# A change to a kernel

A Trainium2 kernel in Tile. Each change is traced through the code before it is run; then its result is given, and at the end why.

## The inputs

From the reference program:

~~~python
D_MODEL = 1024
BATCH = 1
SEQ = 512
DEPTH = 2
GRID_W = 64
CTX_LEN = 256
N_MIXERS = 2
NORM_EPS = 1e-6
FFN_HIDDEN = -(-8 * D_MODEL // (3 * 256)) * 256
LRU_WIDTH = D_MODEL
LRU_BLOCK = 256
LRU_BLOCKS = LRU_WIDTH // LRU_BLOCK
CONV_W = 4
CONV_LEFT = 1
RG_C = 8.0
MLA_HEADS = 8
Q_LORA = 384
KV_LORA = 256
QK_NOPE = 128
QK_ROPE = 64
V_HEAD = 128
SM_SCALE = (QK_NOPE + QK_ROPE) ** -0.5
Q_BLOCK = 128
ROPE_THETA = 10000.0
kernel_name = 'hybrid_rglru_mla_prefix_dit'
_drawn_inputs = setup_inputs
def setup_inputs(seed: int = 0) -> dict:
    key = jax.random.key(seed)
    ks = jax.random.split(key, 24)
    f32 = jnp.float32
    n_lru = (DEPTH + 1) // 2
    n_mla = DEPTH // 2
    r = LRU_WIDTH
    def nrm(k, shape, fan_in):
        return jax.random.normal(k, shape, f32) * fan_in ** -0.5
    def gain(k, shape):
        return 1.0 + 0.05 * jax.random.normal(k, shape, f32)
    a0 = jax.random.uniform(ks[14], (n_lru, 2, r), f32, 0.9, 0.999)
    s = a0 ** (1.0 / RG_C)
    lam = jnp.log(s) - jnp.log1p(-s)
    return {
        'x': jax.random.normal(ks[0], (BATCH, SEQ, D_MODEL), f32),
        'c': jax.random.normal(ks[1], (BATCH, D_MODEL), f32),
        'ctx': jax.random.normal(ks[2], (BATCH, CTX_LEN, D_MODEL), f32),
        'c_ctx': jax.random.normal(ks[3], (D_MODEL,), f32),
        'ada_w': nrm(ks[4], (DEPTH, D_MODEL, 6 * D_MODEL), D_MODEL),
        'ada_b': 0.01 * jax.random.normal(ks[5], (DEPTH, 6 * D_MODEL), f32),
        'norm_mix_g': gain(ks[6], (DEPTH, D_MODEL)),
        'norm_ffn_g': gain(ks[7], (DEPTH, D_MODEL)),
        'ffn_w_in': nrm(ks[8], (DEPTH, D_MODEL, 2 * FFN_HIDDEN), D_MODEL),
        'ffn_w_out': nrm(ks[9], (DEPTH, FFN_HIDDEN, D_MODEL), FFN_HIDDEN),
        'lru_w_in': nrm(ks[10], (n_lru, D_MODEL, 2 * r), D_MODEL),
        'lru_conv_w': nrm(ks[11], (n_lru, CONV_W, r), CONV_W),
        'lru_conv_b': 0.01 * jax.random.normal(ks[12], (n_lru, r), f32),
        'lru_gate_w': nrm(ks[13], (n_lru, 2, 2, LRU_BLOCKS, LRU_BLOCK, LRU_BLOCK), LRU_BLOCK),
        'lru_gate_b': 0.01 * jax.random.normal(ks[15], (n_lru, 2, 2, r), f32),
        'lru_lambda': lam,
        'lru_w_out': nrm(ks[16], (n_lru, r, D_MODEL), r),
        'mla_w_in': nrm(ks[17], (n_mla, D_MODEL, Q_LORA + KV_LORA + QK_ROPE), D_MODEL),
        'mla_q_norm_g': gain(ks[18], (n_mla, Q_LORA)),
        'mla_kv_norm_g': gain(ks[19], (n_mla, KV_LORA)),
        'mla_w_uq': nrm(ks[20], (n_mla, Q_LORA, MLA_HEADS * (QK_NOPE + QK_ROPE)), Q_LORA),
        'mla_w_ukv': nrm(ks[21], (n_mla, KV_LORA, MLA_HEADS * (QK_NOPE + V_HEAD)), KV_LORA),
        'mla_w_o': nrm(ks[22], (n_mla, MLA_HEADS * V_HEAD, D_MODEL), MLA_HEADS * V_HEAD),
        'final_norm_g': gain(ks[23], (D_MODEL,)),
    }
def setup_inputs(seed=0):
    import zlib
    import numpy as np
    out = dict(_drawn_inputs(seed))
    spreads = {}
    factors = {'norm_ffn_g': 2.865,
     'lru_conv_b': 2.921,
     'lru_gate_b': 8.0,
     'mla_q_norm_g': 8.0,
     'mla_kv_norm_g': 8.0}
    for name, (base, spread) in spreads.items():
        noise = np.random.default_rng([zlib.crc32(name.encode()), seed]).standard_normal(out[name].shape)
        drawn = base * np.exp(spread * noise) if base else spread * noise
        out[name] = jnp.asarray(drawn.astype(out[name].dtype))
    for name, factor in factors.items():
        out[name] = (out[name] * factor).astype(out[name].dtype)
    return out
~~~

## The kernel

This version passes the check below. Parts that the changes do not touch are left out, as marked.

~~~python
import math
from contextlib import ExitStack
import concourse.bass as bass
import concourse.tile as tile
from concourse import mybir
from concourse.masks import make_identity
from concourse._compat import with_exitstack
F32 = mybir.dt.float32
F32R = mybir.dt.float32r
AF = mybir.ActivationFunctionType
ALU = mybir.AluOpType
AX = mybir.AxisListType
P = 128
D = 1024
KT = D // P
SEQ = 512
CTX = 256
T = SEQ + CTX
NT = T // P
HID = 2816
EPS = 1e-6
HEADS = 8
NOPE = 128
ROPE = 64
SM_SCALE = (NOPE + ROPE) ** -0.5
LAT = slice(0, SEQ)
CTXS = slice(SEQ, T)
PARTS = (LAT, CTXS)
NB_W = 4
NB_RAW = 2
NB_ADA = 2
class Stream:
    def __init__(self, nc, raw_pool, w_pool):
        self.nc, self.raw_pool, self.w_pool = nc, raw_pool, w_pool
        self.loads, self.units = [], []
        self.loaded = self.split = self.base = 0
        self.raw, self.tiles, self.freed, self.pending = {}, {}, set(), []
    def load(self, cols, emit):
        self.loads.append([cols, emit, 0])
        return len(self.loads) - 1
    def unit(self, load, n, pieces):
        self.units.append((load, n, pieces))
        self.loads[load][2] += 1
        return len(self.units) - 1
    def fill(self):
        while self.loaded < len(self.loads) and self.loaded < min(self.raw, default=self.loaded) + NB_RAW:
            cols, emit, _ = self.loads[self.loaded]
            t = self.raw_pool.tile([P, 2048], F32, name=f"raw{self.loaded}", tag="raw")
            emit(t)
            self.raw[self.loaded] = t
            self.loaded += 1
    def advance(self, limit=1 << 30):
        nc = self.nc
        self.flush()
        while self.split < min(len(self.units), self.base + NB_W, limit):
# ... lines 56 to 58 left out
            hi = self.w_pool.tile([P, 1024], F32R, name=f"wh{i}", tag="wh")
            lo = self.w_pool.tile([P, 1024], F32R, name=f"wl{i}", tag="wl")
# ... lines 61 to 67 left out
    def _low(self, i):
        load, n, pieces = self.units[i]
        raw, (hi, lo) = self.raw[load], self.tiles[i]
        for dst, src in pieces:
            self.nc.vector.tensor_tensor(dst(lo), src(raw), dst(hi).bitcast(F32), op=ALU.subtract)
        self.loads[load][2] -= 1
        if self.loads[load][2] == 0:
            del self.raw[load]
            self.fill()
    def flush(self):
        while self.pending:
            self._low(self.pending.pop(0))
    def get(self, i):
        if i in self.pending:
            self.flush()
        return self.tiles[i]
    def done(self, i):
        self.freed.add(i)
        while self.base in self.freed:
            self.freed.discard(self.base)
            del self.tiles[self.base]
            self.base += 1
        self.advance()
HOOK = None
@with_exitstack
def kernel_body(ctx, tc, x, c, ctx_in, c_ctx, ada_w, ada_b, norm_mix_g, norm_ffn_g, ffn_w_in,
# ... lines 94 to 98 left out
    def hook(name, ap):
        if HOOK is not None:
            HOOK(nc, name, ap)
    const = ctx.enter_context(tc.tile_pool(name="const", bufs=1))
    raw_pool = ctx.enter_context(tc.tile_pool(name="raw", bufs=NB_RAW))
    w_pool = ctx.enter_context(tc.tile_pool(name="w", bufs=NB_W))
    big = ctx.enter_context(tc.tile_pool(name="big", bufs=1))
    tmp = ctx.enter_context(tc.tile_pool(name="tmp", bufs=2))
    hstack, adastack = ExitStack(), ExitStack()
    hpool = hstack.enter_context(tc.tile_pool(name="h0", bufs=1, side="right"))
    hh = hpool.tile([P, KT, T], F32R, name="hh0")
    hl = hpool.tile([P, KT, T], F32R, name="hl0")
    ada_pool = adastack.enter_context(tc.tile_pool(name="ada", bufs=NB_ADA, side="right"))
    psm = ctx.enter_context(tc.tile_pool(name="psm", bufs=3, space=bass.MemoryType.PSUM))
    psa = ctx.enter_context(tc.tile_pool(name="psa", bufs=1, space=bass.MemoryType.PSUM))
    psx = ctx.enter_context(tc.tile_pool(name="psx", bufs=1, space=bass.MemoryType.PSUM))
    def ps_main(name):
        return psm.tile([P, 1024], F32, name=name, tag="main")
    def ps_aux(name):
        return psx.tile([P, 512], F32, name=name, tag="aux")
    ident = const.tile([P, P], F32, name="ident")
    make_identity(nc, ident)
    ones = const.tile([P, P], F32, name="ones")
# ... lines 122 to 124 left out
    xpool = xload.enter_context(tc.tile_pool(name="xload", bufs=1))
    rows_c = xpool.tile([16, P], F32, name="rows_c")
    rows_b = xpool.tile([P, P], F32, name="rows_b")
    rows_d = xpool.tile([101, P], F32, name="rows_d")
    nc.scalar.dma_start(rows_c[0:8, :], c.rearrange("o (k p) -> (o k) p", p=P))
    nc.scalar.dma_start(rows_c[8:16, :], c_ctx.rearrange("(k p) -> k p", p=P))
    xtok = xpool.tile([P, NT, D], F32, name="xtok")
# ... lines 132 to 135 left out
    NQ, QK = 4, 2
    ada0_tiles = {}
    def ada0_load(q):
        for kq in range(KT // QK):
            t = xpool.tile([P, QK, 2, 256], F32, name=f"ada0_{q}_{kq}", tag="ada0", bufs=8)
            for ch in range(2):
                c0 = ch * D + q * 256
                nc.sync.dma_start(t[:, :, ch, :], ada_w[0, kq * QK * P:(kq + 1) * QK * P, c0:c0 + 256]
                                  .rearrange("(k p) n -> p k n", p=P))
            ada0_tiles[q, kq] = t
# ... lines 146 to 148 left out
    def ada_fill():
        while ada_state["loaded"] < len(adas) and ada_state["loaded"] < ada_state["used"] + NB_ADA:
            i = ada_state["loaded"]
            l, ch, k = adas[i]
            t = ada_pool.tile([P, 1024], F32, name=f"ada{i}", tag="ada")
            nc.gpsimd.dma_start(t, ada_w[l, k * P:(k + 1) * P, ch * D:(ch + 1) * D])
            ada_tiles[i] = t
            ada_state["loaded"] += 1
# ... lines 157 to 159 left out
    for lo_, hi_, src in (
        (0, 8, final_norm_g.rearrange("(r p) -> r p", p=P)),
        (8, 40, lru_conv_w.rearrange("o w (r p) -> (o w r) p", p=P)),
        (40, 48, lru_conv_b.rearrange("o (r p) -> (o r) p", p=P)),
        (48, 80, lru_gate_b.rearrange("o d g (r p) -> (o d g r) p", p=P)),
        (80, 96, lru_lambda.rearrange("o d (r p) -> (o d r) p", p=P)),
# ... lines 166 to 170 left out
    def flat(t):
        return t[:, :]
    def std_units(w, col0, ncols, row0=0, kt=KT, ucols=P):
        ln = st.load(kt * ncols, lambda t: nc.sync.dma_start(
            t[:, :kt * ncols].rearrange("p (k n) -> p k n", k=kt),
            w[row0:row0 + kt * P, col0:col0 + ncols].rearrange("(k p) n -> p k n", p=P)))
        ids = []
        for u in range(ncols // ucols):
            dst = lambda t: t[:, :kt * ucols].rearrange("p (k n) -> p k n", k=kt)
            src = lambda t, u=u: t[:, :kt * ncols].rearrange("p (k n) -> p k n", k=kt)[
                :, :, u * ucols:(u + 1) * ucols]
            ids.append(st.unit(ln, kt * ucols, [(dst, src)]))
        return ids
    u_units, gate_units = [None] * 4, [[None] * 2 for _ in range(4)]
    g_units, lo_units = [[None] * 2 for _ in range(4)], [[None] * 2 for _ in range(4)]
    def lru_out_unit(n, half):
        return std_units(lru_w_out[0], half * 512, 512, row0=n * 256, kt=2, ucols=512)[0]
    def lru_gate_unit(n, d):
        def emit(t):
            for g in range(2):
                nc.sync.dma_start(t[:, g * 512:(g + 1) * 512].rearrange("p (k n) -> p k n", k=2),
                                  lru_gate_w[0, d, g, n].rearrange("(k p) n -> p k n", p=P))
        return st.unit(st.load(1024, emit), 1024, [(flat, lambda t: t[:, :1024])])
    STEPS = (
# ... lines 195 to 218 left out
    HPH = (8, 8, 6)
# ... lines 220 to 268 left out
    def wo_units(half):
        ids = []
        for q in range(2):
            ids += std_units(mla_w_o[0], q * 512, 512, row0=half * 512, kt=4, ucols=256)
        return ids
    add_mla()
    add_ffn(1)
    cols_b = const.tile([P, P], F32, name="cols_b")
    cols_d = const.tile([P, 101], F32, name="cols_d")
    csil = const.tile([P, KT, 32], F32, name="csil")
    dve.memset(csil, 0.0)
    srow = xpool.tile([16, P], F32, name="srow")
# ... lines 281 to 285 left out
    mod = const.tile([P, 2, 6, 2, KT], F32, name="mod")
    gm = const.tile([P, 4, 2, KT], F32, name="gm")
# ... lines 288 to 293 left out
    def ada0_step(q, kq):
        if kq == 0:
            ada_ps["q"] = psa.tile([P, 512], F32, name=f"psada0{q}", tag="ada")
        ps = ada_ps["q"]
        t = ada0_tiles.pop((q, kq)).rearrange("p k c n -> p k (c n)")
        for k2 in range(QK):
            k = kq * QK + k2
            for j in range(4):
                pe.matmul(ps[32 * j:32 * j + 32, :P], csil[:, k, :], t[:, k2, j * P:(j + 1) * P],
                          start=k == 0, stop=k == KT - 1)
    def ada0_evac(q):
        sb = tmp.tile([P, 256], F32, name=f"ada0sb{q}", tag="adasb", bufs=1)
        act.activation(sb[:, :P], ada_ps["q"][:, :P], AF.Copy)
        px = ps_aux(f"ada0x{q}")
        pe.transpose(px[:, :P], sb[:, :P], ident)
        pv = px[:, :P].rearrange("p (h j r) -> p h j r", h=2, j=2)
        for v in range(2):
            for ch in range(2):
                dve.tensor_tensor(mod[:, 0, ch, v, 2 * q:2 * q + 2], pv[:, ch, :, v],
                                  adab(0, ch)[:, 2 * q:2 * q + 2], op=ALU.add)
            dve.scalar_tensor_tensor(gm[:, 0, v, 2 * q:2 * q + 2], mod[:, 0, 1, v, 2 * q:2 * q + 2], 1.0,
                                     gcol(0)[:, 2 * q:2 * q + 2], op0=ALU.add, op1=ALU.mult)
    def ada_evac():
        if ada_state["evac"] is None:
            return
        i, l, ch, sb = ada_state["evac"]
        ada_state["evac"] = None
# ... lines 321 to 324 left out
        for v in range(2):
            dve.tensor_tensor(mod[:, l, ch, v, :].rearrange("p (j c) -> p j c", j=4), pv[:, :, :, v],
                              adab(l, ch).rearrange("p (j c) -> p j c", j=4), op=ALU.add)
        if ch in (1, 4):
            w = l + (2 if ch == 4 else 0)
            for v in range(2):
                dve.scalar_tensor_tensor(gm[:, w, v, :], mod[:, l, ch, v, :], 1.0, gcol(w),
                                         op0=ALU.add, op1=ALU.mult)
    def ada_step(n=1):
        for _ in range(n):
            ada_evac()
            i = ada_state["used"]
            if i >= len(adas):
                return
            ada_fill()
            l, ch, k = adas[i]
            if k == 0:
                ada_ps[0] = psa.tile([P, 512], F32, name=f"psada{i}", tag="ada")
            ps = ada_ps[0]
            t = ada_tiles.pop(i)
            for j in range(4):
                pe.matmul(ps[32 * j:32 * j + 32, :256], csil[:, k, :], t[:, j * 256:(j + 1) * 256],
# ... lines 347 to 349 left out
            if k == KT - 1:
                sb = tmp.tile([P, 256], F32, name=f"adasb{i}", tag="adasb", bufs=1)
                act.activation(sb, ps[:, :256], AF.Copy)
                ada_state["evac"] = (i, l, ch, sb)
    def ada_until(l, ch):
        n = (l * 6 + ch - 1) * KT - ada_state["used"]
        if n > 0:
            ada_step(n)
        if n >= 0:
            ada_evac()
    xT = big.tile([P, KT, T], F32, name="xT")
    ss6 = const.tile([P, NT], F32, name="ss6")
    junk = hh.rearrange("p k t -> p (k t)")
    for t in range(NT):
        act.activation(junk[:, t * D:(t + 1) * D], xtok[:, t, :], AF.Square, accum_out=ss6[:, t:t + 1])
    for rows, n, cols in ((rows_b, 128, cols_b), (rows_d, 101, cols_d)):
        pt = ps_aux(f"pt_{n}")
# ... lines 367 to 370 left out
    CTXG, LATG = (1, CTXS), (0, LAT)
    HALF0, HALF1 = (0, slice(0, 256)), (0, slice(256, SEQ))
    rst = const.tile([P, NT], F32, name="rst")
    acc = big.tile([P, T], F32, name="acc")
    def tiles_of(s):
        return range(s.start // P, s.stop // P)
    def rstd(ss, dst, n):
        dve.tensor_scalar(dst, ss, 1.0 / n, EPS, op0=ALU.mult, op1=ALU.add)
        act.activation(dst, dst, AF.Sqrt)
        dve.reciprocal(dst, dst)
    def col_rstd(sq, s, n, name):
        px = ps_aux(f"cst_{name}")
        r = tiles_of(s)
        for i, t in enumerate(r):
            pe.matmul(px[:, i:i + 1], sq[:, t * P:(t + 1) * P], ones[:, 0:1], start=True, stop=True)
        rstd(px[:, :len(r)], rst[:, r[0]:r[-1] + 1], n)
    def bcast(s, name, R, off):
        for i, t in enumerate(tiles_of(s)):
            dg = tmp.tile([P, P], F32, name=f"dg_{name}{t}", tag="dg")
            dve.tensor_scalar(dg, ident, rst[:, t:t + 1], None, op0=ALU.mult)
            pe.matmul(R[:, off + i * P:off + (i + 1) * P], ones, dg, start=True, stop=True)
    def norm_tile(k, w, l, ch, R, roff, group, hh, hl):
        v, s = group
        n = s.stop - s.start
        t = tmp.tile([P, T], F32, name=f"nt{w}_{k}_{s.start}", tag="nt")
        dve.scalar_tensor_tensor(t[:, :n], xT[:, k, s], gm[:, w, v, k:k + 1], R[:, roff:roff + n],
                                 op0=ALU.mult, op1=ALU.mult)
        act.activation(hh[:, k, s], t[:, :n], AF.Identity, bias=mod[:, l, ch, v, k:k + 1])
        return lambda: dve.scalar_tensor_tensor(
            hl[:, k, s], t[:, :n], mod[:, l, ch, v, k:k + 1], hh[:, k, s].bitcast(F32),
            op0=ALU.add, op1=ALU.subtract)
    class Norm:
        def __init__(self, w, l, ch, group, hh, hl, name):
            self.a = (w, l, ch)
            self.group, self.h, self.name = group, (hh, hl), name
        def stats(self):
            flush_acc()
            col_rstd(acc, self.group[1], D, self.name)
        def spread(self):
            self.R = ps_aux(f"R_{self.name}")
            bcast(self.group[1], self.name, self.R, 0)
        def tiles(self, k0, k1):
            low = None
            for k in range(k0, k1):
                nxt = norm_tile(k, *self.a, self.R, 0, self.group, *self.h)
                if low:
                    low()
                low = nxt
            if low:
                low()
    def boundary(last_group, na):
        n = len(last_group)
        i0, i1 = (0, 1) if n == 4 else (n // 4, n // 2)
        per = -(-KT // (n - i1 - 1)) if n - i1 > 1 else KT
# ... lines 425 to 436 left out
    def entry(units, na, nb):
        hh, hl = na.h
        def mm(j, k, g):
            u, ps, off, _ = units[j]
            wh, wl = st.get(u)
            mm3(ps, wk(wh, k), wk(wl, k), hh[:, k], hl[:, k], [g[1]], k == 0, k == KT - 1, off)
        ja = [j for j in range(len(units)) if units[j][3]]
        for n, j in enumerate(ja):
            for k in range(KT):
# ... lines 446 to 451 left out
        for k in range(KT + 1):
            if k < KT:
                low[k] = norm_tile(k, *nb.a, nb.R, 0, nb.group, hh, hl)
            if k:
                low[k - 1]()
                for j in range(len(units)):
                    mm(j, k - 1, nb.group)
    accs = []
    def flush_acc():
        while accs:
            accs.pop(0)()
    def residual(m, ps, l, ch, group, stat):
        v, s = group
        dve.scalar_tensor_tensor(xT[:, m, s], ps[:, s], mod[:, l, ch, v, m:m + 1], xT[:, m, s],
                                 op0=ALU.mult, op1=ALU.add)
        flush_acc()
        if stat:
            if m == 0:
                act.activation(acc[:, s], xT[:, m, s], AF.Square)
            else:
                sq = tmp.tile([P, T], F32, name=f"sq{l}{ch}{m}{s.start}", tag="nt")
                act.activation(sq[:, s], xT[:, m, s], AF.Square)
                accs.append(lambda: dve.tensor_tensor(acc[:, s], acc[:, s], sq[:, s], op=ALU.add))
    def mm3(ps, wh, wl, xh, xl, parts, first, last, off=0):
        for i, (a, b) in enumerate(((wh, xh), (wh, xl), (wl, xh))):
            for s in parts:
                pe.matmul(ps[:, off + s.start:off + s.stop], a, b[:, s],
                          start=first and i == 0, stop=last and i == 2)
    def wk(t, k, n=P):
        return t[:, k * n:(k + 1) * n]
    def prod(ps, unit, xh, xl, parts, kt=KT, off=0, at=None):
        wh, wl = st.get(unit)
        for k in range(kt):
            if at and k in at:
                at[k]()
            mm3(ps, wk(wh, k), wk(wl, k), xh[:, k], xl[:, k], parts, k == 0, k == kt - 1, off)
    SL = [LAT, CTXS]
    def xtr(k):
        ps = ps_main(f"xtr{k}")
        for t in range(NT):
            pe.transpose(ps[:, t * P:(t + 1) * P], xtok[:, t, k * P:(k + 1) * P], ident)
        if k % 2:
            act.activation(xT[:, k, :], ps[:, :T], AF.Copy)
        else:
            dve.tensor_copy(xT[:, k, :], ps[:, :T])
# ... lines 497 to 500 left out
    R0 = ps_main("R0")
    bcast(slice(0, T), "m0", R0, 0)
    Rs = acc
    act.activation(Rs, R0[:, :T], AF.Copy)
    for k in range(5, KT):
        xtr(k)
    p0 = [ps_main(f"p0_{i}") for i in range(3)]
    first3 = [u_units[0][0], u_units[0][1], g_units[0][0]]
    NKQ = KT // QK
    def first_mm(k, i):
        wh, wl = st.get(first3[i])
        mm3(p0[i], wk(wh, k), wk(wl, k), hh[:, k], hl[:, k], SL, k == 0, k == KT - 1)
    for kq in range(NKQ):
        ada0_step(0, kq)
# ... lines 515 to 517 left out
    for q in range(NQ):
        for k in (2 * q, 2 * q + 1):
            lows = [norm_tile(k, 0, 0, 0, Rs, g[1].start, g, hh, hl) for g in (LATG, CTXG)]
            for low in lows:
                low()
# ... lines 523 to 536 left out
    sp = const.tile([P, 16], F32, name="sp")
    lam = cols_d[:, 80:96]
    t1 = const.tile([P, 16], F32, name="t1")
    t2 = const.tile([P, 16], F32, name="t2")
    t3 = const.tile([P, 16], F32, name="t3")
    dve.tensor_scalar(t1, lam, -1.0, None, op0=ALU.mult)
    dve.tensor_tensor(t2, lam, t1, op=ALU.min)
    act.activation(t2, t2, AF.Exp)
    dve.tensor_scalar(t3, t2, 2.0, None, op0=ALU.add)
    dve.reciprocal(t3, t3)
    dve.tensor_tensor(t2, t2, t3, op=ALU.mult)
    dve.tensor_tensor(t3, t2, t2, op=ALU.mult)
    dve.tensor_scalar(sp, t3, 1.0 / 17, 1.0 / 15, op0=ALU.mult, op1=ALU.add)
    for kk in (13, 11, 9, 7, 5, 3, 1):
        dve.tensor_tensor(sp, sp, t3, op=ALU.mult)
        dve.tensor_scalar(sp, sp, 1.0 / kk, None, op0=ALU.add)
    dve.tensor_tensor(sp, sp, t2, op=ALU.mult)
    dve.tensor_scalar(t1, t1, 0.0, None, op0=ALU.max)
    dve.scalar_tensor_tensor(sp, sp, 2.0, t1, op0=ALU.mult, op1=ALU.add)
    m4 = const.tile([P, 16], F32, name="m4")
    p4 = const.tile([P, 16], F32, name="p4")
    m8 = const.tile([P, 16], F32, name="m8")
# ... lines 559 to 561 left out
    gbh = const.tile([P, 32], F32, name="gbh")
# ... lines 563 to 566 left out
    lp = lru.enter_context(tc.tile_pool(name="lru", bufs=1))
    lt = lambda nm, tag, bufs, dt=F32, sh=T: lp.tile([P, sh] if isinstance(sh, int) else sh, dt,
                                                     name=nm, tag=tag, bufs=bufs)
    def conv(k, ps, uh, ul, kk):
        y = lt(f"yc{k}", "yc", 2)
        act.activation(y, ps[:, :T], AF.Identity, scale=convw(1, k), bias=convb(k))
        for a, b in ((0, SEQ), (SEQ, T)):
            for tap, o in ((0, -1), (2, 1), (3, 2)):
                s0, s1 = max(a, a - o), min(b, b - o)
                dve.scalar_tensor_tensor(y[:, s0:s1], ps[:, s0 + o:s1 + o], convw(tap, k), y[:, s0:s1],
                                         op0=ALU.mult, op1=ALU.add)
        act.activation(uh[:, kk, :], y, AF.Copy)
        dve.tensor_tensor(ul[:, kk, :], y, uh[:, kk, :].bitcast(F32), op=ALU.subtract)
        return y
    def lru_out(n, m, mt, group, stat=False):
        wh, wl = st.get(lo_units[n][m // 4])
        ps = ps_main(f"lo{n}_{m}")
        groups = (LATG, CTXG) if group is None else (group,)
        for k in range(2):
            o = k * 512 + (m % 4) * P
            mm3(ps, wh[:, o:o + P], wl[:, o:o + P], mt[0][:, k], mt[1][:, k],
                [g[1] for g in groups], k == 0, k == 1)
        for g in groups:
            residual(m, ps, 0, 2, g, stat)
    gs = {}
    def gates1(n, d, kk, uh, ul):
        wh, wl = st.get(gate_units[n][d])
        gs["t", d, kk] = tt = []
        for g in range(2):
# ... lines 596 to 600 left out
            gi = (d * 2 + g) * 8 + 2 * n + kk
            act.activation(th, ps[:, :T], AF.Tanh, scale=0.5, bias=gbh[:, gi:gi + 1])
            tt.append(th)
        if kk == 1:
            st.done(gate_units[n][d])
    def gates2(n, d, kk, y):
        tr, ti = gs["t", d, kk]
        ci = d * 8 + 2 * n + kk
        cs = slice(ci, ci + 1)
        a = tmp.tile([P, T], F32, name=f"a{n}{d}{kk}", tag="nt")
        b = lt(f"b{n}{d}{kk}", "b", 3)
        gs["ab", d, kk] = (a, b)
        act.activation(b, tr, AF.Exp, scale=m8[:, cs], bias=m8[:, cs])
        act.activation(a, tr, AF.Exp, scale=m4[:, cs], bias=m4[:, cs])
        act.activation(tr, tr, AF.Tanh, scale=p4[:, cs], bias=p4[:, cs])
        dve.scalar_tensor_tensor(ti, ti, 1.0, y, op0=ALU.add, op1=ALU.mult)
        dve.scalar_tensor_tensor(b, b, 1.0, tr, op0=ALU.add, op1=ALU.mult)
    def gates3(n, d, kk):
        a, b = gs["ab", d, kk]
        ti = gs["t", d, kk][1]
        act.activation(b, b, AF.Sqrt, scale=0.25)
        dve.tensor_tensor(b, b, ti, op=ALU.mult)
        if d == 0:
            dve.tensor_tensor_scan(b[:, CTXS], a[:, CTXS], b[:, CTXS], 0.0, op0=ALU.mult, op1=ALU.add)
            dve.tensor_tensor_scan(b[:, LAT], a[:, LAT], b[:, LAT], b[:, T - 1:T],
                                   op0=ALU.mult, op1=ALU.add)
        else:
            dve.tensor_tensor_scan(b[:, ::-1], a[:, ::-1], b[:, ::-1], 0.0, op0=ALU.mult, op1=ALU.add)
            f = gs["ab", 0, kk][1]
            dve.tensor_tensor(f, f, b, op=ALU.add)
            dve.tensor_tensor(gel[n, kk], f, gel[n, kk], op=ALU.mult)
    gel = {}
    def gelu_of(n, kk, ps):
        ge = lt(f"gel{n}_{kk}", "gel", 4)
        act.activation(ge, ps[:, :T], AF.Gelu_apprx_tanh)
        gel[n, kk] = ge
        st.done(g_units[n][kk])
        ada_step()
    def g_unit(n, kk):
        ps = ps_main(f"g{n}_{kk}")
        prod(ps, g_units[n][kk], hh, hl, SL)
        gelu_of(n, kk, ps)
    def out_part(n, half, part, mt):
        ada_until(0, 2)
        for m in range(half * 4 + part * 2, half * 4 + part * 2 + 2):
            lru_out(n, m, mt, None)
        if part == 1:
            st.done(lo_units[n][half])
            ada_step()
    prev = None
    for n in range(4):
# ... lines 652 to 656 left out
        for kk in range(2):
            if n == 0:
                ps = p0[kk]
            else:
                ps = ps_main(f"u{n}_{kk}")
                prod(ps, u_units[n][kk], hh, hl, SL)
            yc.append(conv(2 * n + kk, ps, uh, ul, kk))
            st.done(u_units[n][kk])
            if n:
# ... lines 666 to 681 left out
        for kk in range(2):
            act.activation(mt[0][:, kk, :], gel[n, kk], AF.Copy)
            dve.tensor_tensor(mt[1][:, kk, :], gel[n, kk], mt[0][:, kk, :].bitcast(F32), op=ALU.subtract)
        prev = mt
    ada_until(0, 4)
    for m in range(KT):
        lru_out(3, m, mt, CTXG, True)
    na = Norm(2, 0, 3, CTXG, hh, hl, "f0a")
    nb = Norm(2, 0, 3, LATG, hh, hl, "f0b")
    def last_lru(m):
        lru_out(3, m, mt, LATG, True)
        if m % 4 == 3:
            st.done(lo_units[3][m // 4])
# ... lines 695 to 697 left out
    def ffn(l, na, nb, nxt):
        ga, gb = na.group, nb.group
        sl = [LAT, CTXS] if l == 0 else [LAT]
        n = T if l == 0 else SEQ
        hh, hl = na.h
        with ExitStack() as es:
            fp = es.enter_context(tc.tile_pool(name=f"ffn{l}", bufs=1))
            def pair_ps(nm):
                if l == 0:
                    return ps_main(nm + "g"), ps_main(nm + "u"), 0
                t = ps_main(nm)
                return t, t, SEQ
            for ph, (ins, outs) in enumerate(ffn_units[l]):
                nh = len(ins)
                ah = fp.tile([P, 8, T], F32R, name=f"ah{l}{ph}", tag="ah")
                al = fp.tile([P, 8, T], F32R, name=f"al{l}{ph}", tag="al")
                made = {}
                if ph == 0:
                    u = []
                    for j in range(2):
                        made[j] = [None, None, 0]
                        for i in range(2):
# ... lines 720 to 727 left out
                            made[j][i], made[j][2] = ps, off
                            u.append((ins[j][i], ps, off, True))
                    entry(u, na, nb)
                for j, (gu, uu) in enumerate(ins):
                    pg, pu, off = made.get(j, (None, None, 0))
                    if pg is None:
                        pg, pu, off = pair_ps(f"f{l}{ph}{j}")
                        prod(pg, gu, hh, hl, sl)
                        ada_step()
                        prod(pu, uu, hh, hl, sl, off=off)
                    elif pu is None:
                        pu = ps_main(f"f{l}{j}1")
                        prod(pu, uu, hh, hl, sl)
                    sg = fp.tile([P, T], F32, name=f"sg{l}{ph}{j}", tag="sg", bufs=2)
                    act.activation(sg[:, :n], pg[:, :n], AF.Silu)
                    dve.tensor_tensor(sg[:, :n], sg[:, :n], pu[:, off:off + n], op=ALU.mult)
                    act.activation(ah[:, j, :n], sg[:, :n], AF.Copy)
                    dve.tensor_tensor(al[:, j, :n], sg[:, :n], ah[:, j, :n].bitcast(F32), op=ALU.subtract)
                    st.done(gu)
                    st.done(uu)
                    ada_step()
                if ph == 0:
                    ada_until(l, 5)
                lastp = ph == len(ffn_units[l]) - 1
                def out_tile(m, groups, done):
                    ps = ps_main(f"fo{l}{ph}{m}")
                    prod(ps, outs[m], ah, al, [g[1] for g in groups], kt=nh)
                    for g in groups:
                        residual(m, ps, l, 5, g, lastp)
                    if done:
                        st.done(outs[m])
                        ada_step()
                both = (gb, ga) if l == 0 else (LATG,)
                for m in range(4 if lastp else KT):
                    out_tile(m, both, True)
                if lastp:
                    if l == 0:
                        ada_until(1, 5)
                    for m in range(4, KT):
                        out_tile(m, (ga,), False)
                    boundary([lambda m=m: out_tile(m, (gb,), True) for m in range(4, KT)], nxt)
    na1 = Norm(1, 1, 0, CTXG, hh, hl, "m1a")
    nb1 = Norm(1, 1, 0, LATG, hh, hl, "m1b")
    ffn(0, na, nb, na1)
    adastack.close()
    hook("x_l0", xT)
    def mla_mix():
        es = ExitStack()
        mp = es.enter_context(tc.tile_pool(name="mla", bufs=1))
        cosb = mp.tile([P, SEQ], F32, name="cosb")
        sinb = mp.tile([P, SEQ], F32, name="sinb")
        nc.scalar.dma_start(cosb, rope_cos)
        nc.scalar.dma_start(sinb, rope_sin)
        kvh = mp.tile([P, 2, T], F32R, name="kvh")
        kvl = mp.tile([P, 2, T], F32R, name="kvl")
        cqh = mp.tile([P, 3, SEQ], F32R, name="cqh")
        cql = mp.tile([P, 3, SEQ], F32R, name="cql")
        ka = mp.tile([P, T], F32R, name="ka")
        kb = mp.tile([P, T], F32R, name="kb")
        es1 = ExitStack()
        m1 = es1.enter_context(tc.tile_pool(name="mla1", bufs=1))
        ckv = m1.tile([P, 2, T], F32, name="ckv")
        cq = m1.tile([P, 3, SEQ], F32, name="cq")
        akv = m1.tile([P, T], F32, name="akv")
        aq = m1.tile([P, SEQ], F32, name="aq")
        def evac_sq(dst, ps, n, accd, first):
            act.activation(dst, ps[:, :n], AF.Copy)
            if first:
                act.activation(accd, ps[:, :n], AF.Square)
            else:
                sq = tmp.tile([P, T], F32, name=f"sqm{n}", tag="nt")
                act.activation(sq[:, :n], ps[:, :n], AF.Square)
                dve.tensor_tensor(accd, accd, sq[:, :n], op=ALU.add)
        def norm_lat(src, accd, dh, dl, kt, n, g0, name, Rp):
            for k in range(kt):
                t = tmp.tile([P, T], F32, name=f"nl{name}{k}", tag="nt")
                dve.scalar_tensor_tensor(t[:, :n], src[:, k, :], cols_d[:, g0 + k:g0 + k + 1], Rp[:, :n],
                                         op0=ALU.mult, op1=ALU.mult)
                act.activation(dh[:, k, :], t[:, :n], AF.Copy)
                dve.tensor_tensor(dl[:, k, :], t[:, :n], dh[:, k, :].bitcast(F32), op=ALU.subtract)
        pA, pB, pC = ps_main("ckv1"), ps_main("ckv0"), ps_main("cq2")
        entry([(mla["ckv1"], pA, 0, True), (mla["ckv0"], pB, 0, True), (mla["cq"][2], pC, 0, False)],
              na1, nb1)
        evac_sq(ckv[:, 1, :], pA, T, akv, True)
        evac_sq(ckv[:, 0, :], pB, T, akv, False)
        st.done(mla["ckv1"])
        st.done(mla["ckv0"])
        swap = [(i + 16) % 32 for i in range(32)]
        def rope(xs, sh):
            dve.stream_shuffle(sh, xs, swap)
            dve.tensor_tensor(sh, sh, sinb, op=ALU.mult)
            dve.tensor_tensor(xs, xs, cosb, op=ALU.mult)
            dve.tensor_tensor(xs, xs, sh, op=ALU.add)
        def cq_unit(k, at):
            ps = ps_main(f"cq{k}")
            prod(ps, mla["cq"][k], hh, hl, [LAT], at=at)
            evac_sq(cq[:, k, :], ps, SEQ, aq, False)
            st.done(mla["cq"][k])
        def kv_norm():
            Rkv = ps_main("Rkv")
            bcast(slice(0, T), "kv", Rkv, 0)
            norm_lat(ckv, akv, kvh, kvl, 2, T, 99, "kv", Rkv)
        def cq_norm():
            Rq = ps_aux("Rq")
            bcast(LAT, "cq", Rq, 0)
            norm_lat(cq, aq, cqh, cql, 3, SEQ, 96, "cq", Rq)
        evac_sq(cq[:, 2, :], pC, SEQ, aq, True)
        st.done(mla["cq"][2])
        cq_unit(0, {6: lambda: col_rstd(akv, slice(0, T), 256, "kv")})
        cq_unit(1, {4: kv_norm})
        ps = ps_main("kr")
        prod(ps, mla["kr"], hh, hl, SL, at={2: lambda: col_rstd(aq, LAT, 384, "cq"), 6: cq_norm})
        kro = m1.tile([P, T], F32, name="kro")
        ksh = m1.tile([P, SEQ], F32, name="ksh")
        act.activation(kro, ps[:, :T], AF.Copy)
        st.done(mla["kr"])
        rope(kro[:, LAT], ksh)
        act.activation(ka, kro, AF.Copy)
        dve.tensor_tensor(kb, kro, ka.bitcast(F32), op=ALU.subtract)
        hstack.close()
        es1.close()
        op = es.enter_context(tc.tile_pool(name="headout", bufs=1))
        es2 = ExitStack()
        hp = es2.enter_context(tc.tile_pool(name="heads", bufs=1))
        vt = {}
        kt_ = {}
        qt = {}
        ot = {}
        def v_part(p, g):
            wh, wl = st.get(mla["ukv"][p])
            wv = lambda w, k: w.rearrange("p (k h s n) -> p k h s n", k=2, h=2, s=2)[:, k, :, 1, :]
            tiles = range(4) if g == 0 else range(4, 6)
            vt[p, g] = [hp.tile([P, len(tiles), 256], F32R, name=f"v{s}{p}{g}", tag=f"v{s}{g}",
                                bufs=2 - g) for s in "hl"]
            vh, vl = vt[p, g]
            ps = ps_main(f"v{p}{g}")
            for i, t in enumerate(tiles):
                ts = slice(t * P, (t + 1) * P)
                o = ps[:, i * 256:(i + 1) * 256]
                for k in range(2):
                    pe.matmul(o, kvh[:, k, ts], wv(wh, k), start=k == 0, stop=False)
                    pe.matmul(o, kvl[:, k, ts], wv(wh, k), start=False, stop=False)
                    pe.matmul(o, kvh[:, k, ts], wv(wl, k), start=False, stop=k == 1)
            split_ps(vh, vl, ps[:, :len(tiles) * 256].rearrange("p (t n) -> p t n", n=256))
        def split_ps(dh, dl, ps):
            act.activation(dh, ps, AF.Copy)
            dve.tensor_tensor(dl, ps, dh.bitcast(F32), op=ALU.subtract)
        def k_part(h):
            p, i = divmod(h, 2)
            wh, wl = st.get(mla["ukv"][p])
            ps = ps_main(f"k{h}")
            for k in range(2):
                o = k * 512 + i * 256
                mm3(ps, wh[:, o:o + P], wl[:, o:o + P], kvh[:, k], kvl[:, k], SL, k == 0, k == 1)
            kt_[h] = (hp.tile([P, T], F32R, name=f"kh{h}", tag="kh", bufs=2),
                      hp.tile([P, T], F32R, name=f"kl{h}", tag="kl", bufs=2))
            split_ps(*kt_[h], ps[:, :T])
            if i == 1:
                st.done(mla["ukv"][p])
        def q_part(h):
            p, i = divmod(h, 2)
            wh, wl = st.get(mla["uqn"][p])
            ps = ps_main(f"q{h}")
            for k in range(3):
                o = k * 256 + i * P
                mm3(ps, wh[:, o:o + P], wl[:, o:o + P], cqh[:, k], cql[:, k], [LAT], k == 0, k == 2)
            qt[h] = (hp.tile([P, SEQ], F32R, name=f"qh{h}", tag="qh", bufs=2),
                     hp.tile([P, SEQ], F32R, name=f"ql{h}", tag="ql", bufs=2))
            split_ps(*qt[h], ps[:, :SEQ])
            if i == 1:
                st.done(mla["uqn"][p])
        qr = {}
        def qr_part(p):
            wh, wl = st.get(mla["uqr"][p])
            ps = ps_main(f"qr{p}")
            for k in range(3):
                mm3(ps, wk(wh, k), wk(wl, k), cqh[:, k], cql[:, k], [LAT], k == 0, k == 2)
            st.done(mla["uqr"][p])
            xs = tmp.tile([P, T], F32, name=f"qx{p}", tag="nt")
            sh = tmp.tile([P, T], F32, name=f"qs{p}", tag="nt")
            act.activation(xs[:, :SEQ], ps[:, :SEQ], AF.Copy)
            rope(xs[:, :SEQ], sh[:, :SEQ])
            for i in range(2):
                h = 2 * p + i
                r = slice(64 * i, 64 * i + 64)
                q = hp.tile([P, SEQ], F32R, name=f"qa{h}", tag="qa", bufs=3)
                act.activation(q[0:64, :], xs[r, :SEQ], AF.Copy)
                qr[h] = q
                s2 = sh[r, :SEQ]
                act.activation(s2.bitcast(F32R), xs[r, :SEQ], AF.Copy)
                dve.tensor_tensor(q[64:128, :], xs[r, :SEQ], s2, op=ALU.subtract)
        KC = ((0, 384, 0), (384, 768, 512))
        small = const.tile([P, 3, 8], F32, name="small")
        def scores(h, qb, i):
            qs = slice(qb * P, (qb + 1) * P)
            (kh, kl), (qh, ql), q = kt_[h], qt[h], qr[h]
            ps = ps_main(f"s{h}{qb}")
            prs = ((qh[:, qs], kh), (qh[:, qs], kl), (ql[:, qs], kh), (q[:, qs], ka),
                   (q[0:64, qs], kb[0:64]))
            for j, (a, b) in enumerate(prs):
                for k0, k1, o in KC:
                    pe.matmul(ps[:, o:o + 384], a, b[:, k0:k1], start=j == 0, stop=j == 4)
            sv = ps.rearrange("p (b n) -> p b n", b=2)[:, :, 0:384]
            sm = small[:, 0, i % 8:i % 8 + 1]
            sr = small[:, 1, i % 8:i % 8 + 1]
            pr = hp.tile([P, 2, 384], F32, name=f"p{h}{qb}", tag="pr", bufs=2)
            dve.tensor_reduce(sm, sv, axis=AX.XY, op=ALU.max)
            dve.tensor_scalar(sm, sm, -SM_SCALE, None, op0=ALU.mult)
            act.activation(pr, sv, AF.Exp, scale=SM_SCALE, bias=sm, accum_out=sr)
            dve.reciprocal(sr, sr)
            dve.tensor_scalar(pr, pr, sr, None, op0=ALU.mult)
            return pr
        pth = {}
        def trans(h, qb, pr):
            if qb % 2 == 0:
                pth[0] = (hp.tile([P, NT, 256], F32R, name=f"pth{h}{qb}", tag="pth", bufs=1),
                          hp.tile([P, NT, 256], F32R, name=f"ptl{h}{qb}", tag="ptl", bufs=1))
            ph_, pl_ = pth[0]
            ps = ps_main(f"t{h}{qb}")
            for kb_ in range(NT):
                pe.transpose(ps[:, kb_ * P:(kb_ + 1) * P],
                             pr[:, kb_ // 3, (kb_ % 3) * P:(kb_ % 3 + 1) * P], ident)
            o = (qb % 2) * P
            pv = ps[:, :T].rearrange("p (t n) -> p t n", n=P)
            split_ps(ph_[:, :, o:o + P], pl_[:, :, o:o + P], pv)
        def pv_part(h, half, px):
            p, i = divmod(h, 2)
            ph_, pl_ = px
            ps = ps_aux(f"o{h}{half}")
            hs_ = slice(i * P, (i + 1) * P)
            for t in range(NT):
                vh, vl = vt[p, t // 4]
                for j, (a, b) in enumerate(((vh, ph_), (vh, pl_), (vl, ph_))):
                    pe.matmul(ps[:, :256], a[:, t % 4, hs_], b[:, t, :], start=t == 0 and j == 0,
                              stop=t == NT - 1 and j == 2)
            if half == 0:
                ot[h] = (op.tile([P, SEQ], F32R, name=f"oh{h}", tag="oh", bufs=4),
                         op.tile([P, SEQ], F32R, name=f"ol{h}", tag="ol", bufs=4))
            qs = slice(half * 256, half * 256 + 256)
            split_ps(ot[h][0][:, qs], ot[h][1][:, qs], ps[:, :256])
        def wo_tile(half, m, groups, done):
            u = mla["wo"][half][m // 2]
            wh, wl = st.get(u)
            ps = ps_main(f"wo{half}{m}")
            for k in range(4):
                o = k * 256 + (m % 2) * P
                oh, ol = ot[half * 4 + k]
                mm3(ps, wh[:, o:o + P], wl[:, o:o + P], oh, ol, [g[1] for g in groups], k == 0, k == 3)
            for g in groups:
                residual(m, ps, 1, 2, g, half == 1)
            if done and m % 2:
                st.done(u)
# ... lines 980 to 985 left out
        k_part(1)
        seq = [(h, qb) for h in range(HEADS) for qb in range(4)]
        work = {}
        for h in range(2, HEADS):
            p = h // 2
            if h % 2:
                work[h - 1] = [lambda h=h: q_part(h), lambda: None, lambda h=h: k_part(h)]
            else:
                work[h - 1] = [lambda h=h: k_part(h), lambda p=p: qr_part(p), lambda h=h: q_part(h),
                               lambda p=p: v_part(p, 0)]
        late_v = {(2 * p, 1): p for p in range(1, 4)}
        prq, ptq = [], []
        for i, (h, qb) in enumerate(seq):
            prq.append((h, qb, scores(h, qb, i)))
            ws = work.get(h, [])
            if qb < len(ws):
                ws[qb]()
            if ptq:
                pv_part(*ptq.pop(0))
            if len(prq) > 1:
                hh_, qq_, pr = prq.pop(0)
                trans(hh_, qq_, pr)
                if qq_ % 2:
                    ptq.append((hh_, qq_ // 2, pth[0]))
            if (h, qb) in late_v:
                v_part(late_v[h, qb], 1)
            if (h, qb) == (4, 2):
                for m in range(KT):
                    wo_tile(0, m, (LATG,), True)
        while ptq:
            pv_part(*ptq.pop(0))
        hh_, qq_, pr = prq.pop(0)
        trans(hh_, qq_, pr)
        pv_part(hh_, 1, pth[0])
        es2.close()
        na2 = Norm(3, 1, 3, HALF0, None, None, "f1a")
        nb2 = Norm(3, 1, 3, HALF1, None, None, "f1b")
        for m in range(KT):
            wo_tile(1, m, (HALF0,), False)
        hpool = ctx.enter_context(tc.tile_pool(name="h1", bufs=1, side="right"))
        na2.h = nb2.h = (hpool.tile([P, KT, SEQ], F32R, name="hh1"), hpool.tile([P, KT, SEQ], F32R, name="hl1"))
        boundary([lambda m=m: wo_tile(1, m, (HALF1,), True) for m in range(KT)], na2)
        es.close()
        return na2, nb2
    na2, nb2 = mla_mix()
    hook("x_mla", xT)
    class Final:
        def __init__(self, group, name):
            self.s, self.name = group[1], name
        def stats(self):
            flush_acc()
            col_rstd(acc, self.s, D, self.name)
            for k in range(KT):
                dve.tensor_scalar(xT[:, k, self.s], xT[:, k, self.s], fin_g[:, k:k + 1], None, op0=ALU.mult)
        def spread(self):
            for t in tiles_of(self.s):
                ps = ps_main(f"fin{t}")
                for k in range(KT):
                    pe.transpose(ps[:, k * P:(k + 1) * P], xT[:, k, t * P:(t + 1) * P], ident)
                o = raw_pool.tile([P, 2048], F32, name=f"fo{t}", tag="raw")[:, :D]
                act.activation(o, ps, AF.Copy, scale=rst[:, t:t + 1])
                nc.sync.dma_start(out[0, t * P:(t + 1) * P, :], o)
        def tiles(self, k0, k1):
            pass
# ... lines 1050 to 1053 left out
_INS = ["x", "c", "ctx", "c_ctx", "ada_w", "ada_b", "norm_mix_g", "norm_ffn_g", "ffn_w_in", "ffn_w_out",
        "lru_w_in", "lru_conv_w", "lru_conv_b", "lru_gate_w", "lru_gate_b", "lru_lambda", "lru_w_out",
        "mla_w_in", "mla_q_norm_g", "mla_kv_norm_g", "mla_w_uq", "mla_w_ukv", "mla_w_o", "final_norm_g"]
_OUTS = [((1, 512, 1024), "float32")]
def _rope_tables():
    import numpy as np
    f = np.float32
    inv = (f(1.0) / (f(10000.0) ** (np.arange(0, 32, 2, dtype=f) / f(32)))).astype(f)
    tok = np.arange(SEQ)
    ang = [np.outer(inv, pos.astype(f)).astype(f) for pos in (tok // 64, tok % 64)]
    cos = np.concatenate([np.cos(a) for a in (ang[0], ang[0], ang[1], ang[1])]).astype(f)
    sin = np.concatenate([-np.sin(ang[0]), np.sin(ang[0]), -np.sin(ang[1]), np.sin(ang[1])]).astype(f)
    return (np.ascontiguousarray(np.concatenate([cos, cos])),
            np.ascontiguousarray(np.concatenate([sin, sin])))
def kernel(**inputs):
# ... lines 1069 to 1077 left out
    for name, a in given.items():
        arrays[f"in_{name}_dram"] = a
        args.append(nc.dram_tensor(f"in_{name}_dram", a.shape, _mybir.dt.from_np(a.dtype), kind="ExternalInput").ap())
    for i, (shape, dtype) in enumerate(_OUTS):
        dt = _mybir.dt.from_np(_np.dtype(dtype))
        args.append(nc.dram_tensor(f"out_{i}_dram", shape, dt, kind="ExternalOutput").ap())
    with _tile.TileContext(nc) as tc:
        kernel_body(tc, *args)
    r = _run(nc, [arrays], core_ids=[0])
    return r.results[0]["out_0_dram"]
~~~

## The check

Each version is built for the chip and then run in the instruction-level simulator with its race detector on. The run must end, and the outputs must be finite and agree with the reference within bounds. A version can fail by a data race, a semaphore race, a deadlock, NaN or inf, wrong values, a read of memory that it has not written, or a refusal by the build. The simulator fills memory that was never written with NaN and refuses most reads of bytes that still belong to an earlier tile. Tile gives a tile its slot at its first write; tiles of one tag take their slots in the order in which the code first writes them, while other ready work may be reordered; a deadlock over slots is found when the kernel is built. The race detector takes semaphore waits and drains, with what follows from them, as order. Queue order serves between TensorE's matmuls and transposes, except in the row-tile case below; on another engine it does not order a compute instruction's write after an earlier compute instruction's read, whatever the distance. It also counts as data races, when nothing orders them, two engines on one PSUM bank and 32-partition quadrant, reads included; two matmuls from different row tiles of one tiling mode into one bank and quadrant; and two Pool instructions in which different Q7 cores both read or both write the same 16 partitions, the cores being counted from each operand's start partition. A wait on an engine's compute instruction covers its earlier compute instructions. Most reads of SBUF or PSUM bytes last written under another tensor's name are refused, padding included.

## Change 1, to the kernel above

~~~diff
--- before.py
+++ after.py
@@ -813,11 +813,11 @@
         st.done(mla["ckv1"])
         st.done(mla["ckv0"])
         swap = [(i + 16) % 32 for i in range(32)]
-        def rope(xs, sh):
-            dve.stream_shuffle(sh, xs, swap)
-            dve.tensor_tensor(sh, sh, sinb, op=ALU.mult)
-            dve.tensor_tensor(xs, xs, cosb, op=ALU.mult)
-            dve.tensor_tensor(xs, xs, sh, op=ALU.add)
+        def rope(dst, src, sh, scale):
+            dve.stream_shuffle(sh, src, swap)
+            dve.scalar_tensor_tensor(dst, src, scale, cosb, op0=ALU.mult, op1=ALU.mult)
+            dve.scalar_tensor_tensor(sh, sh, scale, sinb, op0=ALU.mult, op1=ALU.mult)
+            dve.tensor_tensor(dst, dst, sh, op=ALU.add)
         def cq_unit(k, at):
             ps = ps_main(f"cq{k}")
             prod(ps, mla["cq"][k], hh, hl, [LAT], at=at)
@@ -839,9 +839,9 @@
         prod(ps, mla["kr"], hh, hl, SL, at={2: lambda: col_rstd(aq, LAT, 384, "cq"), 6: cq_norm})
         kro = m1.tile([P, T], F32, name="kro")
         ksh = m1.tile([P, SEQ], F32, name="ksh")
-        act.activation(kro, ps[:, :T], AF.Copy)
+        act.activation(kro[:, CTXS], ps[:, CTXS], AF.Copy)
+        rope(kro[:, LAT], ps[:, LAT], ksh, 1.0)
         st.done(mla["kr"])
-        rope(kro[:, LAT], ksh)
         act.activation(ka, kro, AF.Copy)
         dve.tensor_tensor(kb, kro, ka.bitcast(F32), op=ALU.subtract)
         hstack.close()
@@ -891,9 +891,11 @@
             for k in range(3):
                 o = k * 256 + i * P
                 mm3(ps, wh[:, o:o + P], wl[:, o:o + P], cqh[:, k], cql[:, k], [LAT], k == 0, k == 2)
-            qt[h] = (hp.tile([P, SEQ], F32R, name=f"qh{h}", tag="qh", bufs=2),
-                     hp.tile([P, SEQ], F32R, name=f"ql{h}", tag="ql", bufs=2))
-            split_ps(*qt[h], ps[:, :SEQ])
+            q = [hp.tile([P, SEQ], F32R, name=f"q{c}{h}", tag=f"q{c}", bufs=2) for c in "hl"]
+            qt[h] = q
+            act.activation(q[0], ps[:, :SEQ], AF.Copy, scale=SM_SCALE)
+            dve.scalar_tensor_tensor(q[1], ps[:, :SEQ], SM_SCALE, q[0].bitcast(F32),
+                                     op0=ALU.mult, op1=ALU.subtract)
             if i == 1:
                 st.done(mla["uqn"][p])
         qr = {}
@@ -903,27 +905,23 @@
             for k in range(3):
                 mm3(ps, wk(wh, k), wk(wl, k), cqh[:, k], cql[:, k], [LAT], k == 0, k == 2)
             st.done(mla["uqr"][p])
-            xs = tmp.tile([P, T], F32, name=f"qx{p}", tag="nt")
-            sh = tmp.tile([P, T], F32, name=f"qs{p}", tag="nt")
-            act.activation(xs[:, :SEQ], ps[:, :SEQ], AF.Copy)
-            rope(xs[:, :SEQ], sh[:, :SEQ])
+            xs = tmp.tile([P, T], F32, name=f"qx{p}", tag="nt")[:, :SEQ]
+            sh = tmp.tile([P, T], F32, name=f"qs{p}", tag="nt")[:, :SEQ]
+            rope(xs, ps[:, :SEQ], sh, SM_SCALE)
             for i in range(2):
                 h = 2 * p + i
-                r = slice(64 * i, 64 * i + 64)
+                r, o = slice(64 * i, 64 * i + 64), slice(64 - 64 * i, 128 - 64 * i)
                 q = hp.tile([P, SEQ], F32R, name=f"qa{h}", tag="qa", bufs=3)
-                act.activation(q[0:64, :], xs[r, :SEQ], AF.Copy)
-                qr[h] = q
-                s2 = sh[r, :SEQ]
-                act.activation(s2.bitcast(F32R), xs[r, :SEQ], AF.Copy)
-                dve.tensor_tensor(q[64:128, :], xs[r, :SEQ], s2, op=ALU.subtract)
+                act.activation(q[r, :], xs[r, :], AF.Copy)
+                dve.tensor_tensor(q[o, :], xs[r, :], q[r, :].bitcast(F32), op=ALU.subtract)
+                qr[h] = (q, r)
         KC = ((0, 384, 0), (384, 768, 512))
         small = const.tile([P, 3, 8], F32, name="small")
         def scores(h, qb, i):
             qs = slice(qb * P, (qb + 1) * P)
-            (kh, kl), (qh, ql), q = kt_[h], qt[h], qr[h]
+            (kh, kl), (qh, ql), (q, r) = kt_[h], qt[h], qr[h]
             ps = ps_main(f"s{h}{qb}")
-            prs = ((qh[:, qs], kh), (qh[:, qs], kl), (ql[:, qs], kh), (q[:, qs], ka),
-                   (q[0:64, qs], kb[0:64]))
+            prs = ((qh[:, qs], kh), (qh[:, qs], kl), (ql[:, qs], kh), (q[:, qs], ka), (q[r, qs], kb[r]))
             for j, (a, b) in enumerate(prs):
                 for k0, k1, o in KC:
                     pe.matmul(ps[:, o:o + 384], a, b[:, k0:k1], start=j == 0, stop=j == 4)
@@ -931,12 +929,10 @@
             sm = small[:, 0, i % 8:i % 8 + 1]
             sr = small[:, 1, i % 8:i % 8 + 1]
             pr = hp.tile([P, 2, 384], F32, name=f"p{h}{qb}", tag="pr", bufs=2)
-            dve.tensor_reduce(sm, sv, axis=AX.XY, op=ALU.max)
-            dve.tensor_scalar(sm, sm, -SM_SCALE, None, op0=ALU.mult)
-            act.activation(pr, sv, AF.Exp, scale=SM_SCALE, bias=sm, accum_out=sr)
+            dve.tensor_reduce(sm, sv, axis=AX.XY, op=ALU.max, negate=True)
+            act.activation(pr, sv, AF.Exp, bias=sm, accum_out=sr)
             dve.reciprocal(sr, sr)
-            dve.tensor_scalar(pr, pr, sr, None, op0=ALU.mult)
-            return pr
+            return pr, lambda: act.activation(pr, pr, AF.Copy, scale=sr)
         pth = {}
         def trans(h, qb, pr):
             if qb % 2 == 0:
@@ -961,8 +957,8 @@
                     pe.matmul(ps[:, :256], a[:, t % 4, hs_], b[:, t, :], start=t == 0 and j == 0,
                               stop=t == NT - 1 and j == 2)
             if half == 0:
-                ot[h] = (op.tile([P, SEQ], F32R, name=f"oh{h}", tag="oh", bufs=4),
-                         op.tile([P, SEQ], F32R, name=f"ol{h}", tag="ol", bufs=4))
+                ot[h] = (op.tile([P, SEQ], F32R, name=f"oh{h}", tag="oh", bufs=5),
+                         op.tile([P, SEQ], F32R, name=f"ol{h}", tag="ol", bufs=5))
             qs = slice(half * 256, half * 256 + 256)
             split_ps(ot[h][0][:, qs], ot[h][1][:, qs], ps[:, :256])
         def wo_tile(half, m, groups, done):
@@ -996,27 +992,26 @@
         late_v = {(2 * p, 1): p for p in range(1, 4)}
         prq, ptq = [], []
         for i, (h, qb) in enumerate(seq):
-            prq.append((h, qb, scores(h, qb, i)))
+            pr, normalise = scores(h, qb, i)
+            if ptq:
+                pv_part(*ptq.pop(0))
+            if prq:
+                h_, q_, pr_ = prq.pop(0)
+                trans(h_, q_, pr_)
+                if q_ % 2:
+                    ptq.append((h_, q_ // 2, pth[0]))
+            normalise()
+            prq.append((h, qb, pr))
             ws = work.get(h, [])
             if qb < len(ws):
                 ws[qb]()
-            if ptq:
-                pv_part(*ptq.pop(0))
-            if len(prq) > 1:
-                hh_, qq_, pr = prq.pop(0)
-                trans(hh_, qq_, pr)
-                if qq_ % 2:
-                    ptq.append((hh_, qq_ // 2, pth[0]))
             if (h, qb) in late_v:
                 v_part(late_v[h, qb], 1)
-            if (h, qb) == (4, 2):
-                for m in range(KT):
+            if 18 <= i < 22:
+                for m in range(2 * (i - 18), 2 * (i - 18) + 2):
                     wo_tile(0, m, (LATG,), True)
-        while ptq:
-            pv_part(*ptq.pop(0))
-        hh_, qq_, pr = prq.pop(0)
-        trans(hh_, qq_, pr)
-        pv_part(hh_, 1, pth[0])
+        trans(*prq.pop(0))
+        pv_part(HEADS - 1, 1, pth[0])
         es2.close()
         na2 = Norm(3, 1, 3, HALF0, None, None, "f1a")
         nb2 = Norm(3, 1, 3, HALF1, None, None, "f1b")
~~~

### Trace

1. Hunks in order.
- `rope` takes `dst, src, sh, scale`; the shuffle and the cos product read `src`; two `scalar_tensor_tensor` replace two `tensor_tensor`.
- `kr`: ScalarE copies only `ps[:, CTXS]`; `rope` reads `ps[:, LAT]` from PSUM; `st.done` moves after it.
- `q_part`: same tags `qh`, `ql`; both halves are scaled by `SM_SCALE`.
- `qr_part`: `rope` reads PSUM; high part to `q[r]`, low part to `q[o]`; the copy `s2` is gone.
- `scores`: last pair is `(q[r, qs], kb[r])`; `negate=True`; normalising is deferred to ScalarE.
- `oh`/`ol`: bufs 4 to 5.
- Main loop reordered; `wo_tile(0, ...)` spread over i = 18..21; tail shortened.

2. PSUM reads in `rope`. Does any VectorE instruction take two PSUM tensors? `stream_shuffle(sh, src, swap)` has one input. `scalar_tensor_tensor(dst, src, scale, cosb)` has `src` in PSUM, `cosb` in SBUF, and an immediate scalar. One PSUM input each. On a shuffle from PSUM, the Trainium skill's page "VectorE: DVE Perf Modes" lists STREAM_SHUFFLE with a 1x rate for PSUM operands, so the source is legal. `(sh*scale)*sinb` has both inputs at partition 0. Values: `dst = scale*(src*cos + shuffle(src)*sin)`, the old result times `scale`.

3. Banks in `kr`. The tile is [128, 1024] fp32, two banks. `LAT` is columns 0..511, bank 0, read by VectorE; `CTXS` is 512..767, bank 1, read by ScalarE. Different banks. `kro` is fully written (0..511 by `rope`, 512..767 by the copy) before `act.activation(ka, kro, ...)`. `st.done(mla["kr"])` only releases a weight unit whose matmuls are already traced.

4. `q_part`. `q[1] = ps*SM_SCALE - q[0]`, with `q[0]` the float32r rounding of `ps*SM_SCALE`. Both engines read bank 0, but the VectorE instruction reads `q[0]` and so waits for the ScalarE write. All five score terms carry the scale once: three through `qh`/`ql`, two through `q`, with `ka`/`kb` at scale 1.0. `Exp` without scale and with bias `-max` is then consistent, provided `negate=True` negates the result; the Trainium skill does not say anything on that argument.

5. Start partitions in `qr_part`. Old code for i = 1: `tensor_tensor(q[64:128], xs[64:128], s2)` with `s2 = sh[64:128]`; the copy existed so that both inputs started at 64 while the high part sat in `q[0:64]`. New code:
- i = 0: `r = 0:64`, `o = 64:128`. Inputs `xs[0:64]`, `q[0:64]`; output `q[64:128]`.
- i = 1: `r = 64:128`, `o = 0:64`. Inputs `xs[64:128]`, `q[64:128]`; output `q[0:64]`.
Both inputs share a start partition in each case, which is what the back end compares. All 128 partitions of `q` are written under its own name. A write from 64:128 down to 0:64 on VectorE is new; step 7 returns to it.

6. Values for odd heads. `(q[:, qs], ka)` contracts over 128 partitions: for i = 1 it is low·ka[0:64] + high·ka[64:128]. This equals the even case only if the rope key is duplicated on both halves. The unit `mla["kr"]` is in `add_mla`, left out. The printed old code puts high on 0:64 and low on 64:128 against the same `ka` for every head, and `_rope_tables` returns `concatenate([cos, cos])`; both require the duplicate. So `kb[64:128]` equals `kb[0:64]`, and `kb` is written on all partitions by `tensor_tensor(kb, kro, ...)`.

7. The fifth matmul for odd heads: `pe.matmul(ps[:, o:o+384], q[64:128, qs], kb[64:128, k0:k1])`. Both operands start at partition 64, K = 64, output from partition 0: row position 64 matches both operands. Does it meet another row tile in one bank? The check counts pairs within one tiling mode. Matmuls j = 0..3 use K = 128, a different mode from K = 64. The two j = 4 matmuls share a row tile and go to offsets 0 and 512, two banks. K = 64 matmuls from rows 0 and 64 alternate only between heads: `s{h}3` then `s{h+1}0`, distinct tiles. With `psm` at 3 slots a later tile may reuse the banks, but its first write waits for the release of the earlier tile, after its `Exp`, which waited for those matmuls. The accumulation order is unchanged: `start=j == 0`, `stop=j == 4`. On the output shift of step 5, the skill's rule on start partitions concerns the inputs; 0 and 64 are both quadrant starts.

8. Loop by hand, tags `pr` (2), `pth`/`ptl` (1).
- i = 0 (0,0): scores, normalise, prq = [(0,0)].
- i = 1 (0,1): scores takes the second `pr` slot; trans(0,0) allocates `pth00`; normalise.
- i = 2: `pr02` needs the slot of `pr00`, last read by trans at i = 1. trans(0,1); ptq = [(0,0)].
- i = 3: pv(0,0) is traced before trans(0,2) writes the next `pth`.
- i = 4 (1,0): trans(0,3), ptq = [(0,1)]. i = 5: pv(0,1).
So pv(h,0) runs at 4h+3, pv(h,1) at 4h+5, as in the old loop. Each `normalise` is traced a trip before the `trans` of its `pr`; each closure holds its own `pr`, `sr`; `sr` slots recur after 8 trips.
- i = 31 (7,3): pv(7,0) pops, trans(7,2) does not queue. Tail: trans(7,3), pv(7,1) with `pth[0]` from (7,2). ptq is empty, so dropping `while ptq` loses nothing.

9. Work items now follow pv. `v_part(p,1)` (1 slot) at i = 8p+1 follows pv(2p-1,1) at 8p+1, last reader of `vt[p-1,1]`; its first use is 8p+3. `v_part(p,0)` at 8p-1 has 2 slots. `k_part(h)`/`q_part(h)` during head h-1 reuse the slot of head h-2, already finished. `qr_part(p)` at (2p-1,1): `qa` for 2p and 2p+1 with 2p-1 live makes 3 slots. The order of `st.get`/`st.done` among work items is unchanged.

10. `wo_tile(0, m)`: i = 18..21 give m = 0,1 / 2,3 / 4,5 / 6,7. It reads `ot[0..3]`, complete at i = 17. `ot[4]` is first written at i = 19, while `ot[0..3]` are live until 21: five slots, hence `bufs=5`. `ot[5]` comes at 23, after the release. Stream order: wo unit m//2 is taken at i = 18..21. Other units in that span: i = 18 `k_part(5)` (before wo, as in the old code), i = 20 `k_part(6)` taking `ukv[3]` before wo unit 2, i = 21 `qr_part(3)` taking `uqr[3]` before wo unit 3. `get` returns `self.tiles[i]`, present only for units below `base + 4`. If units are registered in the old use order (wo0..wo3, ukv3, uqr3, uqn3): at i = 20 base is wo2, window wo2, wo3, ukv3, uqr3; at i = 21 base is wo3, window includes uqr3. Both fit. The real order is in `add_mla`, left out.

11. Space. Two more [128, 512] fp32r slots add 4096 bytes per partition; `hstack.close()` has just freed 49152 bytes. The total cannot be formed; growth is small. `headout` lives until `es.close()`, beside `h1` of 32768 bytes, after `heads` is closed.

12. Weighing. No printed line gives a certain fault. The riskiest new access is `(q[r, qs], kb[r])` at row 64 into the bank that K = 128 matmuls accumulate in; it is closed by the tiling-mode condition and by the shared `r` on both operands. Remaining risks, in order met: build refusal (`negate`, space, stream window), then a row-tile race. The forecast is a pass.

Verdict before the run: it passes the check (chance of passing: 66 in 100).

### Result

The version passed the check.

## Why change 1 passed

A near version deadlocked:

~~~text
DeadlockException: Deadlock detected!
Tile raw75_8995 (needed by I-8996, InstDMACopy from kernel.py::255) is waiting for a slot of tag 'raw' of pool 'raw' (bufs=2); all of that tag's slots are held by raw73_8474, raw74_8910.
Tile oh4_8950 (needed by I-8952, InstActivation from kernel.py::873) is waiting for a slot of tag 'oh' of pool 'headout' (bufs=4); all of that tag's slots are held by oh0_8068, oh1_8272, oh2_8510, oh3_8712.
Tile wo02_9000 (needed by I-9001, InstMatmult from kernel.py::478) is waiting for a slot of tag 'main' of pool 'psm' (bufs=3); all of that tag's slots are held by t42_8956, wo00_8966, wo01_8980.
[cut]
~~~

From that version to this one:

~~~diff
--- before.py
+++ after.py
@@ -958,6 +958,6 @@
                               stop=t == NT - 1 and j == 2)
             if half == 0:
-                ot[h] = (op.tile([P, SEQ], F32R, name=f"oh{h}", tag="oh", bufs=4),
-                         op.tile([P, SEQ], F32R, name=f"ol{h}", tag="ol", bufs=4))
+                ot[h] = (op.tile([P, SEQ], F32R, name=f"oh{h}", tag="oh", bufs=5),
+                         op.tile([P, SEQ], F32R, name=f"ol{h}", tag="ol", bufs=5))
             qs = slice(half * 256, half * 256 + 256)
             split_ps(ot[h][0][:, qs], ot[h][1][:, qs], ps[:, :256])
@@ -1008,6 +1008,6 @@
             if (h, qb) in late_v:
                 v_part(late_v[h, qb], 1)
-            if (h, qb) == (4, 3):
-                for m in range(KT):
+            if 18 <= i < 22:
+                for m in range(2 * (i - 18), 2 * (i - 18) + 2):
                     wo_tile(0, m, (LATG,), True)
         trans(*prq.pop(0))
~~~

The tightest place is the slot count of `oh` and `ol`. The rule comes from the code and from Tile's allocation: a tile takes its slot at its first write and, when all of its tag's slots are held, waits until one of the tiles holding them has had its last use. Every `wo_tile(0, m, ...)` reads `ot[0..3]`, so those four slots are freed only after m = 7. `pv_part(4, 0)` writes `oh4` at i = 19.

The original kernel held with `bufs=4` because all eight tiles were traced at `(h, qb) == (4, 2)`, i = 18, before `oh4` existed. This version spreads them over `18 <= i < 22`, so `ot[0..3]` stay live to i = 21 beside `ot[4]`. `bufs=5` supplies that slot, and `ot[5]` comes only at i = 23.

The near version kept `bufs=4` and traced the tiles at `(4, 3)`, i = 19, after `pv_part(4, 0)`. Its message shows oh4_8950 waiting on oh0_8068 to oh3_8712, which need wo02_9000 and later tiles. wo02_9000 waits for `main`, held by t42_8956, wo00_8966 and wo01_8980. Their evacuations likely stand behind the blocked `split_ps` of `ot[4]`; the message does not name that link. The `raw` wait is likely a consequence. That build gives no program. `bufs=5` with `(4, 3)` is not run.

The trace in hindsight. Step 10 decided it: `ot[4]` at i = 19, `ot[0..3]` live until 21, five slots; the counts hold. Step 12 named the row-64 matmul as riskiest, while the near run points to this slot count.

Step 6 is false in "both require the duplicate": only the pairing with `ka` does; `qr_part`, with two heads in one tile, already needs the doubled tables. Step 3 is false in "only releases": `done` also calls `advance`, which runs `flush` and allocates the next `wh`/`wl` tiles, so that work is now traced after `rope`; the pass shows no harm from it.

Steps 6 and 10 rested on left-out `add_mla`, step 4 on a guess about `negate=True`, step 11 on an unformed total. The pass settles these for the build and the simulator: values, stream window, space and the row-tile check. A chip run is not run.

To carry over. When a change moves the last readers of a tag's tiles later in a pipelined loop, find the trip at which the next tile of that tag is first written, count the tiles live there, and compare with `bufs`.
